# Two-layer conditioned network with LRU and S5 recurrences and latent attention

A Trainium2 kernel in Tile, and a series of changes to it. Each change is traced through the code, then its result is given.

The kernel runs two layers over 1280 columns, stored as eight 128-channel tiles. Weights and activations are split into two float32r parts, and TensorE multiplies the parts into PSUM banks, which ScalarE and VectorE evacuate. `start` forms the conditioning vectors, the normalised input and the first projections, while the generator `s5_turns` prepares powers for the S5 recurrence in between. `recurrences` then interleaves gates, scans and projections, and later phases do the low-rank queries and attention. Large tiles rotate through fixed slot counts, 11 for tag `big` and 16 for tag `far`; tracked reads, writes and slot releases order the engines.

## The inputs

The reference program's inputs, by name, type and shape:

~~~text
x: float32 [1, 1024, 1024]
c: float32 [1, 1024]
ctx: float32 [1, 256, 1024]
c_ctx: float32 [1024]
norm_g: float32 [2, 1024]
mod_w: float32 [2, 1024, 3072]
mod_b: float32 [2, 3072]
ev_w_in: float32 [1, 1024, 3072]
lru_conv_w: float32 [1, 4, 1024]
lru_conv_b: float32 [1, 1024]
lru_wr: float32 [1, 2, 8, 128, 128]
lru_br: float32 [1, 2, 1024]
lru_wi: float32 [1, 2, 8, 128, 128]
lru_bi: float32 [1, 2, 1024]
lru_lam: float32 [1, 2, 1024]
s5_lam_re: float32 [1, 2, 32, 64]
s5_lam_im: float32 [1, 2, 32, 64]
s5_log_dt: float32 [1, 2, 32, 64]
s5_b_re: float32 [1, 2, 32, 64, 16]
s5_b_im: float32 [1, 2, 32, 64, 16]
s5_c_re: float32 [1, 2, 32, 16, 64]
s5_c_im: float32 [1, 2, 32, 16, 64]
s5_d: float32 [1, 32, 16]
s5_glu_w: float32 [1, 512, 512]
s5_glu_b: float32 [1, 512]
ev_w_out: float32 [1, 1536, 1024]
mla_w_in: float32 [1, 1024, 1728]
mla_q_norm: float32 [1, 384]
mla_w_uq: float32 [1, 384, 1536]
mla_kv_norm: float32 [1, 256]
mla_w_ukv: float32 [1, 256, 2048]
mla_w_out: float32 [1, 1024, 1024]
final_g: float32 [1024]
~~~

## The kernel

This version passes the check below. Parts that the changes do not touch are left out, as marked.

~~~python
import math
from contextlib import ExitStack
import numpy as np
import concourse.bass as bass
import concourse.tile as tile
from concourse import mybir
F32 = mybir.dt.float32
F32R = mybir.dt.float32r
AF = mybir.ActivationFunctionType
ALU = mybir.AluOpType
PSUM = bass.MemoryType.PSUM
DRAM = bass.MemoryType.DRAM
NCTX, NLAT, NT = 256, 1024, 1280
BLK = ((0, 256), (256, 512), (768, 512))
SEG = ((0, 256, 1), (256, 1024, 0))
CH, NCH = 8, 160
EXT = NCH + 32
MAGIC = 1.5 * 2.0 ** 23
TWO_PI = float(np.float32(6.283185))
ONE_PI = TWO_PI / 2
INV_2PI = 1.0 / (2.0 * math.pi)
C1 = 6.28125
C2 = float(np.float32(np.round((2 * math.pi - C1) * 2 ** 21) / 2 ** 21))
C3 = 2 * math.pi - C1 - C2
EPS = 1e-6
SCALE = 1.0 / math.sqrt(192.0)
def shape_constants():
# ... lines 28 to 50 left out
    return {
        "ident": ident, "sel": np.tile(np.eye(32, 2, dtype=np.float32), (4, 1)), "kpow": kpow, "tau": tau,
        "dmask": dmask.reshape(128, 16), "rope": rope.astype(np.float32),
    }
BATCH_TURNS = (2, 2, 2, 3, 3, 3, 4, 4, 4, 5, 5, 5, 6, 6, 6, 7)
TURNS = (
# ... lines 57 to 67 left out
Q_ORDER = (8, 0, 1, 9, 2, 3, 10, 4, 5, 11, 6, 7)
ROPE_ORDER = np.concatenate([np.arange(0, 16), np.arange(32, 48), np.arange(16, 32), np.arange(48, 64)])
# ... lines 70 to 73 left out
    def chan(a):
        return a.reshape(*a.shape[:-1], -1, 128)
    def wtiles(w, n=128):
        k, m = w.shape
        return w.reshape(k // 128, 128, m // n, n).transpose(2, 1, 0, 3)
    def states(a):
        return a[0].transpose(0, 2, 1).reshape(128, 32)
# ... lines 81 to 117 left out
class Kernel:
    def __init__(self, ctx, tc, t):
        self.tc, self.nc, self.t = tc, tc.nc, t
        self.const = ctx.enter_context(tc.tile_pool(name="const", bufs=1))
        self.dram = ctx.enter_context(tc.tile_pool(name="dram", bufs=1, space=DRAM))
# ... lines 123 to 126 left out
    def pool(self, name, side="left"):
        return self.tc.alloc_tile_pool(name=name, bufs=1, side=side, reuse_waits="tile")
    def tl(self, pool, shape, tag, bufs, dtype=F32):
        self.n += 1
        return pool.tile(shape, dtype, name=f"{tag}_{self.n}", tag=tag, bufs=bufs)
    def big(self, shape=(128, NT), dtype=F32, name="b"):
        self.n += 1
        return self.slots.tile(list(shape), dtype, name=f"{name}_{self.n}", tag="big", bufs=11)
    def far(self, shape=(128, NT), dtype=F32, name="f"):
        self.n += 1
        return self.rslots.tile(list(shape), dtype, name=f"{name}_{self.n}", tag="far", bufs=16)
    def more(self, shape=(128, NT), dtype=F32, name="m"):
        if self.extra is None:
            return self.big(shape, dtype, name)
        self.n += 1
        return self.extra.tile(list(shape), dtype, name=f"{name}_{self.n}", tag="more", bufs=7)
    def bslot(self, shape=(128, NT), dtype=F32, name="s"):
        self.n += 1
        return self.bp.tile(list(shape), dtype, name=f"{name}_{self.n}", tag="b", bufs=8)
# ... lines 146 to 152 left out
    def split(self, raw, pool, tag, bufs, shape):
        nc = self.nc
        self.n += 1
        hi = pool.tile(shape, F32R, name=f"{tag}_hi_{self.n}", tag=tag + "h", bufs=bufs)
        nc.scalar.copy(hi, raw)
        lo = pool.tile(shape, F32R, name=f"{tag}_lo_{self.n}", tag=tag + "l", bufs=bufs)
        nc.vector.tensor_sub(lo, raw, hi.bitcast(F32))
        return hi, lo
    def weights(self, src, k, n=128):
        return self.weight_parts(self.raw_weights(src, k, n))
    def raw_weights(self, src, k, n=128):
        self.n += 1
        raw = self.wp.tile([128, k, n], F32, name=f"wraw_{self.n}", tag="wraw", bufs=1)
        self.nc.sync.dma_start(raw, src)
        return raw
    def weight_parts(self, raw):
        return self.split(raw, self.wp, "w", 2, list(raw.shape))
    def raw_uk(self, h):
        return self.raw_weights(self.t["w_uk"][h], 2)
    def raw_uv(self, pr):
        return self.raw_weights(self.t["w_uv"][pr], 2, 256)
# ... lines 174 to 184 left out
    def load_const(self, *names):
        nc, t = self.nc, self.t
        for name in names:
            a = self.const.tile(list(t[name].shape), F32, name=f"c_{name}", tag=f"c_{name}")
            nc.sync.dma_start(a, t[name])
            setattr(self, name, a)
    def set_const(self):
        nc, c = self.nc, self.const
        self.ones = c.tile([128, 128], F32, name="ones")
        nc.vector.memset(self.ones, 1.0)
        self.ones_r = c.tile([128, 128], F32R, name="ones_r")
        nc.vector.tensor_copy(self.ones_r, self.ones)
        self.eps = c.tile([128, 1], F32, name="eps")
        nc.vector.memset(self.eps, EPS)
        self.anew = c.tile([128, EXT], F32, name="anew")
        nc.vector.memset(self.anew, 1.0)
        nc.vector.memset(self.anew[0:64, 0:1], 0.0)
        nc.vector.memset(self.anew[64:128, EXT - 1:EXT], 0.0)
        self.half_pi = c.tile([128, 1], F32, name="half_pi")
        nc.vector.memset(self.half_pi, math.pi / 2)
        self.cs = c.tile([128, 8, 32], F32, name="cs")
        nc.vector.memset(self.cs, 0.0)
        nc.scalar.activation(self.cs[:, :, 0:2], self.cT, AF.Silu)
        self.gneg = c.tile([128, 29], F32, name="gneg")
        nc.vector.tensor_scalar(self.gneg, self.gains[:, 0:29], -1.0, None, ALU.mult)
        self.mod = {}
        for layer, part in ((0, 0), (0, 1), (0, 2), (1, 0), (1, 1), (1, 2)):
            self.mod[layer, part] = c.tile([128, 2, 8], F32, name=f"mod{layer}{part}")
    def mod_load(self, runs, alloc):
        nc, t = self.nc, self.t
        tiles = []
        for j in range(4):
            m = alloc([128, 2, 512], name="mw")
            c0 = 0
            for layer, part, k0, nk in runs:
                a = part * 1024 + 128 * k0
                nc.sync.dma_start(m[:, :, c0:c0 + 128 * nk],
                                  t["mod_w"][layer, 256 * j:256 * j + 256, a:a + 128 * nk].rearrange("(a p) c -> p a c", a=2))
                c0 += 128 * nk
            tiles.append(m)
        return tiles
    def mod_unit(self, *a):
        for _ in self.mod_steps(*a):
            pass
    def mod_steps(self, runs, tiles, alloc, tag="s5", bufs=2):
        nc = self.nc
        pm = self.bank([128, 512], tag, bufs)
        for kt in range(8):
            g = 32 * (kt % 4)
            nc.tensor.matmul(pm[g:g + 32, :], self.cs[:, kt, :], tiles[kt // 2][:, kt % 2], start=(kt < 4), stop=(kt >= 4))
        row = alloc([128, 512], name="mrow")
        nc.vector.tensor_copy(row, pm)
        yield
        pt = self.bank([128, 4, 2], tag, bufs)
        for cc in range(4):
            nc.tensor.matmul(pt[:, cc], row[:, 128 * cc:128 * cc + 128], self.sel, start=True, stop=True)
        c0 = 0
        for layer, part, k0, nk in runs:
            for i in range(2):
                nc.vector.tensor_add(self.mod[layer, part][:, i, k0:k0 + nk], pt[:, c0:c0 + nk, i],
                                     self.mod_b[:, layer, part, k0:k0 + nk])
            c0 += nk
    def norm_scale(self, layer, k0, nk):
        sc = self.mod[layer, 1]
        g = self.gneg[:, 8 * layer + k0:8 * layer + k0 + nk]
        for i in range(2):
            self.nc.vector.scalar_tensor_tensor(sc[:, i, k0:k0 + nk], sc[:, i, k0:k0 + nk], 1.0, g, ALU.add, ALU.mult)
    def neg_rstd(self, banks, r, n):
        nc = self.nc
        for ps, s, z in banks:
            nc.scalar.activation(r[:, s:s + z], ps, AF.Ln, bias=self.eps, scale=1.0 / n)
        for ps, s, z in banks:
            e = r[:, s:s + z]
            t = self.row((128, z))
            nc.scalar.activation(e, e, AF.Exp, scale=-0.5)
            nc.scalar.activation(t, e, AF.Square, scale=math.sqrt(0.5 / n))
            nc.vector.scalar_tensor_tensor(t, ps, n * EPS, t, ALU.add, ALU.mult)
            nc.vector.scalar_tensor_tensor(e, t, -1.5, e, ALU.add, ALU.mult)
        return r
    def column_sums(self, acc, n=NT, tag="g", bufs=3):
        blocks = BLK if n == NT else [(s, min(512, n - s)) for s in range(0, n, 512)]
        banks = []
        for s, z in blocks:
            p = self.bank([128, z], tag, bufs)
            self.nc.tensor.matmul(p, self.ones, acc[:, s:s + z], start=True, stop=True)
            banks.append((p, s, z))
        return banks
# ... lines 272 to 289 left out
        nc.vector.tensor_mul(t, t, h)
        nc.vector.scalar_tensor_tensor(e, t, -1.5, e, ALU.add, ALU.mult)
        return e
    def spread(self, rstd, tag="g", bufs=3):
        e, n = rstd
        banks = []
        for s, z in BLK if n == NT else [(s, min(512, n - s)) for s in range(0, n, 512)]:
            p = self.bank([128, z], tag, bufs)
            for a in range(0, z, 128):
                j = (s + a) // 128
                self.nc.tensor.matmul(p[:, a:a + 128], e[:, j:j + 1].to_broadcast([128, 128]), self.ident, start=True, stop=True)
            banks.append((p, s, z))
        return banks
    def s5_turns(self):
        nc, c = self.nc, self.const
        tt, ts, stt = nc.vector.tensor_tensor, nc.vector.tensor_scalar, nc.vector.scalar_tensor_tensor
        LR, LI, LD = self.s5p[:, 0], self.s5p[:, 1], self.s5p[:, 2]
        NP = 19
        sm = self.far([128, 9, 32], name="s5a")
        dt, lr, th, n_, u, den, nr, x1, x2 = (sm[:, i] for i in range(9))
        self.s5_rho, self.s5_u8, self.s5_f = (c.tile([128, *z], F32, name=n)
                                              for n, z in (("s5rho", (32,)), ("s5u8", (32,)), ("s5f", (2, 32))))
        v, w, sn, hs = (self.far([128, 32, NP], name=n) for n in ("s5v", "s5w", "s5sin", "s5half"))
        bc = lambda a: a.unsqueeze(2).to_broadcast([128, 32, NP])
        kk = lambda i: self.kpow[:, i].unsqueeze(1).to_broadcast([128, 32, NP])
        nc.scalar.activation(dt, LD, AF.Exp)
        tt(lr, LR, dt, ALU.mult)
        tt(w, bc(lr), kk(1), ALU.mult)
        nc.scalar.activation(w, w, AF.Exp)
        tt(th, LI, dt, ALU.mult)
        ts(n_, th, INV_2PI, MAGIC, ALU.mult, ALU.add)
        ts(n_, n_, -MAGIC, None, ALU.add)
        stt(u, n_, -C1, th, ALU.mult, ALU.add)
        stt(u, n_, -C2, u, ALU.mult, ALU.add)
        stt(u, n_, -C3, u, ALU.mult, ALU.add)
        ts(u, u, INV_2PI, None, ALU.mult)
        tt(v, bc(u), kk(0), ALU.mult)
        ts(sn, v, MAGIC, -MAGIC, ALU.add, ALU.add)
        tt(v, v, sn, ALU.subtract)
        nc.scalar.activation(hs, v, AF.Sin, scale=ONE_PI)
        nc.scalar.activation(sn, v, AF.Sin, scale=TWO_PI)
        yield
        nc.vector.tensor_copy(self.s5_u8, v[:, :, 18])
        nc.vector.tensor_copy(self.s5_rho, w[:, :, 18])
        tt(hs, hs, hs, ALU.mult)
        ts(hs, hs, -2.0, 1.0, ALU.mult, ALU.add)
        tt(hs, hs, w, ALU.mult)
        tt(sn, sn, w, ALU.mult)
        self.s5pow = self.dram.tile([2, 128, 32 * NP], F32, name="s5pow")
        for i, p in enumerate((hs, sn)):
            nc.gpsimd.dma_start(self.s5pow[i], p.rearrange("p g k -> p (g k)"))
        yield
        ts(nr, hs[:, :, 17], -1.0, None, ALU.add)
        ai = sn[:, :, 17]
        tt(den, LR, LR, ALU.mult)
        tt(x1, LI, LI, ALU.mult)
        tt(den, den, x1, ALU.add)
        nc.vector.reciprocal(den, den)
        tt(x1, nr, LR, ALU.mult)
        tt(x2, ai, LI, ALU.mult)
        tt(x1, x1, x2, ALU.add)
        tt(self.s5_f[:, 0], x1, den, ALU.mult)
        tt(x1, ai, LR, ALU.mult)
        tt(x2, nr, LI, ALU.mult)
        tt(x1, x1, x2, ALU.subtract)
        tt(self.s5_f[:, 1], x1, den, ALU.mult)
    def s5_small(self):
# ... lines 357 to 359 left out
        Pre, Pim = (sp.tile([128, 32, 19], F32, name=n) for n in ("s5pre", "s5pim"))
# ... lines 361 to 363 left out
        ccp = sp.tile([128, 2, 32, 16], F32, name="s5c")
        nc.sync.dma_start(ccp, t["s5bc"][:, 2:4])
        bb = sp.tile([128, 2, 33, 16], F32, name="s5bb")
# ... lines 367 to 378 left out
    def s5_phases(self):
        nc = self.nc
        self.phdr = self.dram.tile([16, 128, 3, 2, NCH], F32, name="phdr")
        for q in range(4):
# ... lines 383 to 392 left out
            for i, a in enumerate((n, v, m)):
                nc.gpsimd.dma_start(self.phdr[4 * q:4 * q + 4, :, i].rearrange("b p g c -> p b (g c)"),
                                  a.rearrange("p (b g) c -> p b (g c)", b=4))
            yield
    def s5_weights(self, Pre, Pim, bb, ccp):
        nc, sp = self.nc, self.sp
        tt, stt = nc.vector.tensor_tensor, nc.vector.scalar_tensor_tensor
        scr = self.s5scr = self.dram.tile([16, 128, 4, 2, 128], F32, name="s5scr")
        seq = self.s5seq = self.dram.tile([32, 16, 256], F32, name="s5seq")
# ... lines 402 to 404 left out
        for Q in range(8):
            gs = slice(4 * Q, 4 * Q + 4)
            if Q % 4 == 0:
                Kt = self.tl(sp, [128, 4, 144], "s5K", 1)
                pads = []
                for k in range(2):
                    p = self.tl(sp, [128, 16, 32], "pad", 2)
                    nc.gpsimd.memset(p, 0.0)
                    hg = slice(4 * Q, 4 * Q + 16)
                    nc.vector.tensor_copy(p[0:64, :, 0:16], bb[0:64, k, hg])
# ... lines 415 to 453 left out
            for g4 in range(4):
                g = 4 * Q + g4
                o = pk[32 * g4:32 * g4 + 32]
                for k in range(2):
                    C = Cs[k][:, g4].rearrange("p m h -> p (m h)")
# ... lines 459 to 471 left out
    def start(self, outs):
        nc, t = self.nc, self.t
        mp = self.pool("mod0")
        mw = lambda shape, name: self.tl(mp, shape, name, 6)
        unit = lambda part, u: ((0, part, 4 * u, 4),)
        xt, xp, self.n0 = [], [], []
        def load_x(n):
            for kt in range(len(xt), len(xt) + n):
                x = self.big([128, NT], name="xT")
                nc.sync.dma_start(x, t["xT"][kt])
                xt.append(x)
        def raw(nt, alloc=None):
            if not alloc:
                return self.raw_weights(t["w_in"][nt], 8)
            r = alloc([128, 8, 128], name="wraw")
            nc.sync.dma_start(r, t["w_in"][nt])
            return r
        GAP = ((0, 256), (258, 512), (770, 512))
        WIDE = ((0, 258), *GAP[1:])
        def products(w, p, src, kt, blocks):
            for b, (s, z) in enumerate(blocks):
                self.mm3(p[b], (w[0][:, kt], w[1][:, kt]), tuple(a[:, s:s + z] for a in src[kt]), kt == 0, kt == 7)
        def pair(ws, src, blocks=BLK):
            ps = [[], []]
            for i in range(10):
                for n, tag in enumerate(("mm", "g")):
                    k = i - 2 * n
                    if k == 0:
                        ps[n] += [self.bank([128, z], tag, 3) for _, z in blocks]
                    if 0 <= k < 8:
                        products(ws[n], ps[n], src, k, blocks)
                yield ps
        def x_parts(kt):
            x = xt[kt]
            hi, lo = (self.far([128, NT + 2], F32R, n) for n in ("xhi", "xlo"))
            for s, z, i in SEG:
                e, g = slice(s, s + z), slice(s + 2 - 2 * i, s + z + 2 - 2 * i)
                nc.scalar.activation(hi[:, g], x[:, e], AF.Copy, scale=sc[:, i, kt:kt + 1])
                nc.vector.scalar_tensor_tensor(lo[:, g], x[:, e], sc[:, i, kt:kt + 1], hi.bitcast(F32)[:, g], ALU.mult, ALU.subtract)
            xp.append((hi, lo))
            sq = self.big([128, NT], name="sq") if kt else acc
            nc.scalar.activation(sq, x, AF.Square)
            if kt:
                nc.vector.tensor_add(acc, acc, sq)
        def normed(kt):
            x = xt[kt]
            for s, z, i in SEG:
                e = slice(s, s + z)
                nc.vector.scalar_tensor_tensor(x[:, e], x[:, e], sc[:, i, kt:kt + 1], rs[:, e], ALU.mult, ALU.mult)
        def n_parts(kt):
            x = xt[kt]
            hi, lo = self.far(dtype=F32R, name="n0hi"), self.far(dtype=F32R, name="n0lo")
            for s, z, i in SEG:
                e = slice(s, s + z)
# ... lines 526 to 529 left out
        by_chunk = lambda a: a.rearrange("p (c j) -> p j c", j=CH)
        def chunks(p, copy, rs=None):
            o = self.big([128, CH, NCH], name="chunks")
            for q, (s, z) in zip(p, BLK):
                d = o[:, ::-1, s // CH:(s + z) // CH]
                if rs is None:
                    copy(d, by_chunk(q[:, 0:z]))
                else:
                    nc.vector.tensor_mul(d, by_chunk(q[:, 0:z]), by_chunk(rs[:, s:s + z]))
            return o
        def shift_of(w):
            p = self.bank([128, 4], "s5", 2)
            for kt in range(8):
                nc.tensor.matmul(p, w[0][:, kt], parts[:, kt], start=kt == 0, stop=False)
                nc.tensor.matmul(p, w[1][:, kt], parts[:, kt], start=False, stop=kt == 7)
            return p
        def bias_of(p, shift):
            bias = self.tl(self.const, [128, 2], "bias0", 2)
            if shift:
                nc.vector.tensor_reduce(bias, p.rearrange("p (a i) -> p i a", a=2), mybir.AxisListType.X, ALU.add)
            else:
                nc.vector.tensor_copy(bias, p)
            return bias
        def put(o, dst, bias):
            for s, z, i in SEG:
                c = slice(s // CH, (s + z) // CH)
                nc.scalar.activation(o[:, :, c], o[:, :, c], AF.Identity, bias=bias[:, i:i + 1])
            nc.gpsimd.dma_start(dst, o)
        with self.tc.manual_schedule():
            self.load_const("s5p", "kpow", "cT", "sel", "mod_b", "gains")
            self.set_const()
            turns = self.s5_turns()
            next(turns)
            m = [self.mod_load(unit(1, 0), mw)]
            raws = [raw(16)]
            load_x(1)
            raws.append(raw(17, self.big))
            load_x(3)
            m.append(self.mod_load(unit(1, 1), mw))
            load_x(4)
            self.load_const("ident")
            self.load_const("tau", "lru", "dmask", "s5d")
            sh, sc = self.mod[0, 0], self.mod[0, 1]
            self.mod_unit(unit(1, 0), m[0], self.row)
            self.norm_scale(0, 0, 4)
            ws = [self.weight_parts(raws[0])]
            acc = self.big([128, NT], name="acc0")
            run = pair(ws, xp, GAP)
            x_parts(0)
            ws.append(self.weight_parts(raws[1]))
            r = raw(18)
            m.append(self.mod_load(unit(0, 0), mw))
            next(run)
            x_parts(1)
            next(run)
            x_parts(2)
            next(turns)
            x_parts(3)
            next(turns, None)
            steps = self.mod_steps(unit(1, 1), m[1], self.row)
            next(steps)
            next(run)
            next(steps, None)
            self.norm_scale(0, 4, 4)
            m.append(self.mod_load(unit(0, 1), mw))
            next(run)
            x_parts(4)
            x_parts(5)
            next(run)
            w2 = [self.split(r, mp, "wx", 2, [128, 8, 128])]
            r = raw(19)
            x_parts(6)
            x_parts(7)
            steps = self.mod_steps(unit(0, 0), m[2], self.row)
            next(run)
            next(steps)
            next(run)
            next(steps, None)
            rs = self.big(name="rs0")
            sums = []
            def sum_of(b):
                s, z = BLK[b]
                p = self.bank([128, z], "s5", 2)
                nc.tensor.matmul(p, self.ones, acc[:, s:s + z], start=True, stop=True)
                sums.append((p, s, z))
            ps = next(run)
            steps = self.mod_steps(unit(0, 1), m[3], self.row)
            next(steps)
            sum_of(1)
            sum_of(2)
            o = [chunks(ps[0], nc.scalar.copy)]
            self.neg_rstd(sums, rs, 1024)
            next(run)
            sum_of(0)
            next(steps, None)
            parts = self.const.tile([128, 8, 2, 2], F32R, name="shparts")
            shT = sh.rearrange("p i k -> p k i")
            nc.vector.tensor_copy(parts[:, :, 0], shT)
            nc.vector.tensor_sub(parts[:, :, 1], shT, parts.bitcast(F32)[:, :, 0])
            for kt in range(8):
                for k in range(2):
                    nc.scalar.copy(xp[kt][k][:, 256:258], parts[:, kt, k])
            self.neg_rstd(sums[2:], rs, 1024)
            ps = next(run)
            o.append(chunks(ps[1], None, rs))
            w2.append(self.split(r, mp, "wx", 2, [128, 8, 128]))
            r = raw(0)
            m.append(self.mod_load(unit(2, 0), mw))
            run = pair(w2, xp, WIDE)
            nc.vector.tensor_mul(o[0][:, ::-1], o[0][:, ::-1], by_chunk(rs))
            normed(0)
            w3 = []
            for i in range(10):
                ps = next(run)
                if i == 1:
                    shifts = [shift_of(w) for w in ws]
                if i == 3:
                    for k in range(2):
                        put(o[k], outs[k], bias_of(shifts[k], True))
                if i == 0:
                    m.append(self.mod_load(unit(2, 1), mw))
                if i < 7:
                    normed(i + 1)
                if i in (3, 6):
                    w3.append(self.weight_parts(r))
                    r = raw(1 if i == 3 else 20)
                if i in (5, 8):
                    next(steps, None)
                if i in (4, 7):
                    steps = self.mod_steps(unit(2, (i - 4) // 3), m[4 + (i - 4) // 3], self.row)
                    next(steps)
                if i >= 2:
                    n_parts(i - 2)
                if i in (7, 9):
                    k = i // 2 - 1
                    bias = bias_of(ps[k - 2][0][:, 256:258], False)
                    o.append(chunks(ps[k - 2], None, rs))
                    put(o[k], outs[k], bias)
            run = pair(w3, self.n0)
            self.lru_prep()
            mp.release()
            self.gp = self.pool("gw")
            self.sp = self.pool("setup")
            self.xa, self.us = {}, {}
            phases = self.s5_phases()
            for i in range(10):
                ps = next(run)
                if i == 1:
                    small = self.s5_small()
                if i < 8:
                    next(phases)
                if i == 7:
                    self.first = [self.tl(self.wp, [128, 8, 128], t, 2, F32R) for t in ("wh", "wl")]
                    nc.scalar.copy(self.first[0], r)
                    nc.vector.tensor_sub(self.first[1], r, self.first[0].bitcast(F32))
                if i in (7, 9):
                    h = i // 2 - 3
                    for b, p in enumerate(ps[h]):
# ... lines 688 to 692 left out
        return self.s5_weights(*small)
    def row(self, shape=(128, 512), name="row"):
        return self.tl(self.rp, list(shape), "row", 2)
    def w_in(self, nts, evacs=()):
        ws = [self.weights(self.t["w_in"][nt], 8) for nt in nts]
        ps = [[self.bank([128, z], tag, 3) for _, z in BLK] for tag, _ in zip(("mm", "g"), nts)]
        def part(w, p, b, kt):
            s, z = BLK[b]
            self.mm3(p[b], (w[0][:, kt], w[1][:, kt]), tuple(a[:, s:s + z] for a in self.n0[kt]), kt == 0, kt == 7)
        if len(nts) == 1:
            for b in range(3):
                for kt in range(8):
                    part(ws[0], ps[0], b, kt)
        else:
            for kt in range(8):
                for w, p in zip(ws, ps):
                    for b in range(3):
                        part(w, p, b, kt)
# ... lines 711 to 714 left out
    def fill(self, n=1):
        for _ in range(n):
            if self.fillers:
                self.raw_in(*self.fillers.pop(0))
    def raw_in(self, nt, out):
        nc = self.nc
        self.w_in((nt,), (self.raw_evac(out),))
    def raw_evac(self, out):
        def evac(p, s, z):
            o = self.row((128, z))
            self.nc.scalar.copy(o, p)
            self.nc.sync.dma_start(out[:, s:s + z], o)
        return evac
    def lru_prep(self):
        nc = self.nc
        lam = self.lru[:, :, 5:7]
        sp = self.big([128, 4, 8, 2], name="lrusp")
        e, s, s2, q = (sp[:, i] for i in range(4))
        tt, ts, stt = nc.vector.tensor_tensor, nc.vector.tensor_scalar, nc.vector.scalar_tensor_tensor
        nc.scalar.activation(e, lam, AF.Abs)
        nc.scalar.activation(e, e, AF.Exp, scale=-1.0)
        ts(s, e, 2.0, None, ALU.add)
        nc.vector.reciprocal(s, s)
        tt(s, s, e, ALU.mult)
        tt(s2, s, s, ALU.mult)
        ts(q, s2, 1.0 / 17, 1.0 / 15, ALU.mult, ALU.add)
        for k in (13, 11, 9, 7, 5, 3, 1):
            tt(q, q, s2, ALU.mult)
            ts(q, q, 1.0 / k, None, ALU.add)
        tt(q, q, s, ALU.mult)
        ts(e, lam, -1.0, 0.0, ALU.mult, ALU.max)
        stt(q, q, 2.0, e, ALU.mult, ALU.add)
        self.lru_s = self.const.tile([128, 2, 8, 2], F32, name="lrus")
        ts(self.lru_s[:, 0], q, -8.0, None, ALU.mult)
        ts(self.lru_s[:, 1], q, 4.0, None, ALU.mult)
    def store(self):
        while self.stores:
            self.nc.sync.dma_start(*self.stores.pop(0))
    def conv_in(self, h, p, b):
        s, z = BLK[b]
# ... lines 755 to 758 left out
    def conv_tap(self, h, i):
        k, d = ((0, -2), (1, -1), (3, 1))[i]
        x, u = self.xa[h], self.us[h][0]
        for s, z, _ in SEG:
            a, b = s + max(0, -d), s + z - max(0, d)
            self.nc.vector.scalar_tensor_tensor(u[:, a:b], x[:, a + d:b + d], self.lru[:, h, k:k + 1], u[:, a:b], ALU.mult, ALU.add)
    def conv_parts(self, h):
        del self.xa[h]
        self.us[h] += self.split_big(self.us[h][0])
# ... lines 768 to 773 left out
    def s5t(self, shape, tag, bufs=1):
        return self.tl(self.sp, shape, tag, bufs)
    def recurrences(self, steps):
# ... lines 777 to 780 left out
        class Head:
            def __init__(x, h):
                x.h, x.r, x.i, x.a, x.raw, x.gw = h, {}, {}, {}, {}, {}
            def U(x, d):
                x.raw[d] = self.tl(self.gp, [128, 2, 128], "gwraw", 2)
                nc.sync.dma_start(x.raw[d], self.t["gate_w"][x.h, :, 2 * d:2 * d + 2])
            def V(x, d):
                x.gw[d] = self.split(x.raw.pop(d), self.gp, "gw", 2, [128, 2, 128])
            def G(x, d, q):
                o = (x.i if q else x.r)[d] = self.big(name="ri"[q])
                hi, lo = self.us[x.h][1:]
                for s, z in BLK:
                    p = self.bank([128, z], "g", 3)
                    self.mm3(p, (x.gw[d][0][:, q], x.gw[d][1][:, q]), (hi[:, s:s + z], lo[:, s:s + z]), True, True)
                    k = 7 + 2 * d + q
                    nc.scalar.activation(o[:, s:s + z], p, AF.Sigmoid, bias=self.lru[:, x.h, k:k + 1])
            def A(x, d):
                x.a[d] = self.big(name="a")
                nc.scalar.activation(x.a[d], x.r[d], AF.Exp, scale=self.lru_s[:, 0, x.h, d:d + 1])
            def H(x, d):
                nc.scalar.activation(x.r[d], x.r[d], AF.Tanh, scale=self.lru_s[:, 1, x.h, d:d + 1])
            def Q(x, d):
                nc.scalar.activation(x.r[d], x.r[d], AF.Sqrt)
            def M(x, d):
                nc.vector.tensor_mul(x.i[d], x.i[d], self.us[x.h][0])
            def B(x, d):
                stt(x.i[d], x.a[d], 1.0, x.i[d], ALU.add, ALU.mult)
            def D(x, d):
                nc.vector.tensor_mul(x.i[d], x.i[d], x.r[d])
            def N(x, d):
                r, a, i = x.r[d], x.a[d], x.i[d]
                if d == 0:
                    scan(r, a, i, 0.0, ALU.mult, ALU.add)
                    if x.h < 7:
                        nc.gpsimd.dma_start(self.mixdr[x.h], x.r.pop(0))
                else:
                    scan(rv(r, 0, NCTX), rv(a, 0, NCTX), rv(i, 0, NCTX), 0.0, ALU.mult, ALU.add)
                    scan(rv(r, NCTX, NLAT), rv(a, NCTX, NLAT), rv(i, NCTX, NLAT), r[:, 0:1], ALU.mult, ALU.add)
            def Y(x):
                if x.h < 7:
                    nc.gpsimd.dma_start(self.mixdr[x.h], x.r.pop(1), accum_op=ALU.add)
                else:
                    nc.vector.tensor_add(x.r[0], x.r[0], x.r.pop(1))
            def C(x, i):
                self.conv_tap(x.h, i)
            def I(x):
                del self.xa[x.h]
                x.hi = self.big([128, NT], F32R, name="hi")
                nc.scalar.copy(x.hi, self.us[x.h][0])
            def O(x):
                lo = self.big([128, NT], F32R, name="lo")
                nc.vector.tensor_sub(lo, self.us[x.h][0], x.hi.bitcast(F32))
                self.us[x.h] += x.hi, lo
        class Batch:
            def __init__(x, b):
                x.b = b
            def l(x):
                w = x.w = self.s5t([128, 5, 2, 128], "s5wt", 2)
                nc.sync.dma_start(w[:, 0:4], self.s5scr[x.b])
                for g in range(2):
                    a = self.s5seq[2 * x.b + g]
# ... lines 842 to 853 left out
            def a(x):
                x.p = [self.bank([128, 2, NCH], "s5", 2) for _ in range(2)]
                for g in range(2):
                    for k in range(2):
                        nc.tensor.matmul(x.p[g][:, k], x.w[:, k, g], x.U[:, g], start=True, stop=True)
            def s(x):
                x.t2 = self.s5t([128, 2, 2, NCH], "t2")
                x.G = self.s5t([128, 2, 2, EXT], "G")
                S = x.G[:, :, :, 0:NCH]
# ... lines 863 to 867 left out
            def r(x):
                H = self.s5t([128, 4 * EXT + 2], "H")
# ... lines 870 to 874 left out
                Hv = H[:, 1:1 + n].rearrange("p (k g c) -> p k g c", k=2, g=2)
                nc.gpsimd.memset(Hv[0:64, :, :, 0:1], 0.0)
                nc.gpsimd.memset(Hv[64:128, :, :, EXT - 1:EXT], 0.0)
                nc.vector.tensor_copy(Hv[64:128, :, :, 0:32], Hv[64:128, :, :, NCH:EXT])
                x.H = Hv[:, :, :, 0:NCH]
            def d(x):
                tt(x.t2, x.ph[:, 1:3], x.H[:, ::-1], ALU.mult)
                R = x.R = x.G[:, :, :, 0:NCH]
                tt(R, x.H, x.ph[:, 0].unsqueeze(1).to_broadcast([128, 2, 2, NCH]), ALU.mult)
                tt(R, R, x.t2, ALU.subtract)
            def o(x):
                self.store()
                p = self.bank([128, 2, NCH], "s5", 2)
                for g in range(2):
                    nc.tensor.matmul(p[:, g], x.w[:, 4, g], x.U[:, g], start=True, stop=False)
                    nc.tensor.matmul(p[:, g], x.w[:, 2, g], x.R[:, 0, g], start=False, stop=False)
                    nc.tensor.matmul(p[:, g], x.w[:, 3, g], x.R[:, 1, g], start=False, stop=True)
                y = self.s5t([128, 2, NCH], "y")
                nc.scalar.copy(y, p)
# ... lines 894 to 897 left out
        gates = [(20 + i, self.gbdr[128 * i:128 * i + 128]) for i in range(4)] + [(8 + h, self.gadr[h]) for h in range(8)]
        tiles = [("gate", *gates.pop(0))]
        for n in range(8):
            tiles += [("head", n + 1, None)] if 0 < n < 7 else [("gate", *gates.pop(0))]
            tiles.append(("gate", *gates.pop(0)))
        tiles += [("gate", *g) for g in gates] + [("glu", i, None) for i in range(4)]
        tiles += [("out", j, None) for j in range(16)]
        class Tiles:
            n, b, n_raw = 0, 0, 1
            raws, ws, ps = [], [self.first], {}
            def load(x):
                if x.n_raw < len(tiles):
# ... lines 910 to 914 left out
            def W(x):
                if x.raws:
                    x.ws.append(self.weight_parts(x.raws.pop(0)))
                    x.load()
            def P(x):
# ... lines 920 to 924 left out
                s, z = BLK[b]
                w = x.ws[0]
                src = {"glu": lambda: x.y, "out": lambda: self.mix[6 * (i % 2):6 * (i % 2) + 6]}.get(kind, lambda: self.n0)()
                if kind != "out" or i % 2 == 0:
# ... lines 929 to 935 left out
                elif kind == "gate":
                    o = self.row((128, z))
                    nc.scalar.activation(o, p, AF.Silu)
                    self.stores.append((out[:, s:s + z], o))
# ... lines 940 to 946 left out
                if x.b == 0:
                    x.n += 1
                    x.ws.pop(0)
            yg, y, g, gb, m, ga = {}, [None] * 4, {}, {}, {}, {}
            def Z(x, i):
                self.store()
                x.yg[i] = self.big(name="yg")
                nc.sync.dma_start(x.yg[i], self.ydr[128 * i:128 * i + 128].rearrange("p j c -> p (j c)"))
# ... lines 955 to 961 left out
            def F(x, h):
                self.store()
                if h < 7:
                    x.m[h] = self.big(name="mixa")
                    nc.sync.dma_start(x.m[h], self.mixdr[h])
                else:
                    x.m[h] = heads[h].r.pop(0)
                x.ga[h] = self.big(name="ga")
                nc.sync.dma_start(x.ga[h], self.gadr[h])
            def S(x, h):
                m, g = x.m.pop(h), x.ga.pop(h)
                nc.vector.tensor_mul(m, m, g)
                self.mix[h] = self.split_big(m, alloc=self.far)
            def J(x, i):
                x.gb[i] = self.big(name="gb")
                nc.sync.dma_start(x.gb[i], self.gbdr[128 * i:128 * i + 128])
            def K(x, i):
                g, gb = x.g.pop(i), x.gb[i].rearrange("p (c j) -> p j c", j=CH)
                nc.vector.tensor_mul(g, g, x.yg.pop(i))
                nc.vector.tensor_mul(gb, g.rearrange("p (j c) -> p j c", j=CH), gb)
            def T(x, i):
                self.mix[8 + i] = self.split_big(x.gb.pop(i), alloc=self.bslot)
            def E(x):
                self.store()
                next(steps, None)
        heads = [Head(h) for h in range(8)]
        batches = [Batch(b) for b in range(16)]
# ... lines 989 to 991 left out
        stream = Tiles()
        def run(w, n):
            k, a, age = w[0], tuple(map(int, w[1:-1])), -1 if w[-1] == "-" else int(w[-1])
            if k in "WPERZXFSJKT":
# ... lines 996 to 1003 left out
        with self.tc.manual_schedule():
            for w in ahead(TURNS[0], "UV"):
                run(w, -1)
            stream.load()
            for _ in range(3):
                stream.P()
            stream.W()
            for n in range(8):
# ... lines 1012 to 1016 left out
                for w in TURNS[min(max(n - 1, 0), 1) + (n == 7)]:
                    run(w, n)
                    if w[0] == "G":
                        while late:
# ... lines 1021 to 1029 left out
    def layer0(self):
        nc, tc = self.nc, self.tc
        dr = lambda name, shape: self.dram.tile(shape, F32, name=name)
# ... lines 1033 to 1070 left out
        def load_xr(dt):
            self.xrs[dt] = self.big([128, NT], name="xr")
            nc.sync.dma_start(self.xrs[dt], self.t["xT"][dt])
# ... lines 1074 to 1091 left out
    def load_x1(self, dt):
        x = self.big(name="n1x")
        self.nc.sync.dma_start(x, self.x1dr[dt])
        return x
# ... lines 1096 to 1113 left out
    def proj1(self, nt, lat, spread=False, alloc=None):
# ... lines 1115 to 1118 left out
        bias = self.wp.tile([128, 2], F32, name=f"bias{nt}", tag="bias", bufs=4)
# ... lines 1120 to 1141 left out
    def low_rank(self, nts, lat, alloc=None):
# ... lines 1143 to 1158 left out
        return os, self.column_sums(acc, n), n
    def normed(self, os, sums, n, g0, alloc):
        nc = self.nc
        r = self.neg_rstd(sums, self.big([128, n], name="rq"), 128 * len(os))
        res = []
        for m, o in enumerate(os):
            nc.vector.scalar_tensor_tensor(o, o, self.gneg[:, g0 + m:g0 + m + 1], r, ALU.mult, ALU.mult)
            res.append(self.split_big(o, n, alloc))
        return res
# ... lines 1168 to 1180 left out
    def layer1(self):
# ... lines 1182 to 1184 left out
        self.gdr = self.dram.tile([8, 128, NLAT], F32, name="gdr")
# ... lines 1186 to 1204 left out
    def gate1(self, h):
        g, bias = self.proj1(6 + h, True)
        self.nc.scalar.activation(g, g, AF.Silu, bias=bias[:, 1:2])
        self.nc.gpsimd.dma_start(self.gdr[h], g)
    def queries(self):
        nc = self.nc
        self.qdr = self.dram.tile([8, 128, NLAT], F32, name="qdr")
        self.qrdr = self.dram.tile([4, 128, NLAT], F32, name="qrdr")
# ... lines 1213 to 1242 left out
    def qraw(self):
        return self.tl(self.at2, [128, NLAT], "qraw", 1)
# ... lines 1245 to 1250 left out
        def part(e):
            nc.scalar.copy(q[0][:, e], raw[:, e])
            nc.vector.tensor_sub(q[1][:, e], raw[:, e], q[0].bitcast(F32)[:, e])
# ... lines 1254 to 1260 left out
        def part_r(e):
            nc.scalar.copy(qr[:, e], raw_r[:, e])
            nc.vector.tensor_sub(qr[other, e], raw_r[other, e], qr.bitcast(F32)[other, e])
        yield [lambda e=e: part_r(e) for e in halves]
        yield q, qr
    def load_gate(self, h):
        sg = self.big([128, NLAT], name="sgl")
        self.nc.sync.dma_start(sg, self.gdr[h])
        return sg, self.big([128, NLAT], name="oh")
# ... lines 1270 to 1291 left out
    def attention(self):
        nc = self.nc
        self.odr = self.dram.tile([8, 128, NLAT], F32, name="odr")
# ... lines 1295 to 1316 left out
            def L(x, e, n):
                x.S[e][n] = self.bank([128, 512], "S", 4)
                products(x.u, e, x.S[e][n], BLK[n][0], 512)
            def C(x):
                c = self.bank([128, 2, 256], "Sc", 1)
                for e in range(2):
                    x.S[e][0] = c[:, e]
                    products(x.u, e, x.S[e][0], 0, 256)
            def T(x, e, n):
                nc.vector.reduce_max(x.sm[e][:, n:n + 1], x.S[e][n], axis=mybir.AxisListType.X)
# ... lines 1327 to 1349 left out
            def R(x, t):
                nc.vector.tensor_sub(x.lo[t], x.pt[t], x.hi[t].bitcast(F32))
# ... lines 1352 to 1357 left out
            def W(x, t):
                for i in range(2):
                    for v in vs[x.u[0] // 2][2 * t + i]:
                        x.weigh(v, x.hi[t][:, i])
            def V(x, t):
                for i in range(2):
                    x.weigh(vs[x.u[0] // 2][2 * t + i][0], x.lo[t][:, i])
# ... lines 1365 to 1374 left out
        with self.tc.manual_schedule():
# ... lines 1376 to 1379 left out
            raw = {}
            def split(n):
                w[n] = self.weight_parts(raw.pop(n))
            made = {}
# ... lines 1384 to 1430 left out
        def load(h):
            raws[h] = self.row()
            nc.sync.dma_start(raws[h], self.odr[h, :, 0:512])
        def part(h):
            self.o_part(0, h, raws.pop(h))
            if h + 2 < 7:
                load(h + 2)
# ... lines 1438 to 1516 left out
        def load(h):
            raws[h] = self.row()
            nc.sync.dma_start(raws[h], self.odr[h, :, 512:1024])
        def part(h):
            self.o_part(1, h, raws.pop(h))
            if h + 2 < 7:
                load(h + 2)
# ... lines 1524 to 1548 left out
    def release(self):
        self.at2.release()
        self.at1.release()
        self.bp.release()
        self.slots.release()
        self.rp.release()
        self.wp.release()
def program(tc, t, upto=None):
    with ExitStack() as ctx:
        k = Kernel(ctx, tc, t)
        for phase in ((k.layer0, k.layer1), (k.attention, k.release)):
            with tc.tile_pool(name="ps", bufs=1, space=PSUM, reuse_waits="tile") as k.ps:
                for step in phase:
                    step()
def kernel(**inputs):
# ... lines 1564 to 1567 left out
    t = {k: nc.dram_tensor(f"in_{k}", a.shape, F32, kind="ExternalInput").ap() for k, a in arrays.items()}
    t["out"] = nc.dram_tensor("out_xT", (8, 128, NLAT), F32, kind="ExternalOutput").ap()
# ... lines 1570 to 1574 left out
~~~

## The check

Each version is built for the chip and then run in the instruction-level simulator with its race detector on. The run must end, and the outputs must be finite and agree with the reference within bounds. A version can fail by a data race (a PSUM bank conflict among them), a semaphore race, a deadlock, NaN or inf, wrong values, a read of memory that it has not written, or a refusal by the build. The simulator fills memory that was never written with NaN and refuses most reads of bytes that still belong to an earlier tile. Tile gives a tile its slot at its first write; tiles of one tag take their slots in the order in which the code first writes them, while other ready work may be reordered; a deadlock over slots is found when the kernel is built.

## Change 1, to the kernel above

~~~diff
--- before.py
+++ after.py
@@ -305,11 +305,11 @@
         tt, ts, stt = nc.vector.tensor_tensor, nc.vector.tensor_scalar, nc.vector.scalar_tensor_tensor
         LR, LI, LD = self.s5p[:, 0], self.s5p[:, 1], self.s5p[:, 2]
         NP = 19
-        sm = self.far([128, 9, 32], name="s5a")
+        sm = self.big([128, 9, 32], name="s5a")
         dt, lr, th, n_, u, den, nr, x1, x2 = (sm[:, i] for i in range(9))
         self.s5_rho, self.s5_u8, self.s5_f = (c.tile([128, *z], F32, name=n)
                                               for n, z in (("s5rho", (32,)), ("s5u8", (32,)), ("s5f", (2, 32))))
-        v, w, sn, hs = (self.far([128, 32, NP], name=n) for n in ("s5v", "s5w", "s5sin", "s5half"))
+        v, w, sn, hs = (self.big([128, 32, NP], name=n) for n in ("s5v", "s5w", "s5sin", "s5half"))
         bc = lambda a: a.unsqueeze(2).to_broadcast([128, 32, NP])
         kk = lambda i: self.kpow[:, i].unsqueeze(1).to_broadcast([128, 32, NP])
         nc.scalar.activation(dt, LD, AF.Exp)
@@ -613,14 +613,21 @@
                 nc.tensor.matmul(p, self.ones, acc[:, s:s + z], start=True, stop=True)
                 sums.append((p, s, z))
             ps = next(run)
-            steps = self.mod_steps(unit(0, 1), m[3], self.row)
-            next(steps)
             sum_of(1)
             sum_of(2)
             o = [chunks(ps[0], nc.scalar.copy)]
             self.neg_rstd(sums, rs, 1024)
             next(run)
             sum_of(0)
+            self.neg_rstd(sums[2:], rs, 1024)
+            ps = next(run)
+            o.append(chunks(ps[1], None, rs))
+            w2.append(self.split(r, mp, "wx", 2, [128, 8, 128]))
+            r = raw(0)
+            m.append(self.mod_load(unit(2, 0), mw))
+            run = pair(w2, xp, WIDE)
+            steps = self.mod_steps(unit(0, 1), m[3], self.row)
+            next(steps)
             next(steps, None)
             parts = self.const.tile([128, 8, 2, 2], F32R, name="shparts")
             shT = sh.rearrange("p i k -> p k i")
@@ -629,30 +636,20 @@
             for kt in range(8):
                 for k in range(2):
                     nc.scalar.copy(xp[kt][k][:, 256:258], parts[:, kt, k])
-            self.neg_rstd(sums[2:], rs, 1024)
-            ps = next(run)
-            o.append(chunks(ps[1], None, rs))
-            w2.append(self.split(r, mp, "wx", 2, [128, 8, 128]))
-            r = raw(0)
-            m.append(self.mod_load(unit(2, 0), mw))
-            run = pair(w2, xp, WIDE)
             nc.vector.tensor_mul(o[0][:, ::-1], o[0][:, ::-1], by_chunk(rs))
             normed(0)
             w3 = []
             for i in range(10):
                 ps = next(run)
-                if i == 1:
-                    shifts = [shift_of(w) for w in ws]
-                if i == 3:
+                if i == 0:
                     for k in range(2):
-                        put(o[k], outs[k], bias_of(shifts[k], True))
-                if i == 0:
+                        put(o[k], outs[k], bias_of(shift_of(ws[k]), True))
                     m.append(self.mod_load(unit(2, 1), mw))
                 if i < 7:
                     normed(i + 1)
-                if i in (3, 6):
+                if i in (2, 5):
                     w3.append(self.weight_parts(r))
-                    r = raw(1 if i == 3 else 20)
+                    r = raw(1 if i == 2 else 20)
                 if i in (5, 8):
                     next(steps, None)
                 if i in (4, 7):
@@ -811,16 +808,13 @@
                 r, a, i = x.r[d], x.a[d], x.i[d]
                 if d == 0:
                     scan(r, a, i, 0.0, ALU.mult, ALU.add)
-                    if x.h < 7:
-                        nc.gpsimd.dma_start(self.mixdr[x.h], x.r.pop(0))
                 else:
                     scan(rv(r, 0, NCTX), rv(a, 0, NCTX), rv(i, 0, NCTX), 0.0, ALU.mult, ALU.add)
                     scan(rv(r, NCTX, NLAT), rv(a, NCTX, NLAT), rv(i, NCTX, NLAT), r[:, 0:1], ALU.mult, ALU.add)
             def Y(x):
+                nc.vector.tensor_add(x.r[0], x.r[0], x.r.pop(1))
                 if x.h < 7:
-                    nc.gpsimd.dma_start(self.mixdr[x.h], x.r.pop(1), accum_op=ALU.add)
-                else:
-                    nc.vector.tensor_add(x.r[0], x.r[0], x.r.pop(1))
+                    nc.gpsimd.dma_start(self.mixdr[x.h], x.r.pop(0))
             def C(x, i):
                 self.conv_tap(x.h, i)
             def I(x):
~~~

The change moves the `s5_turns` scratch tiles from tag `far` to tag `big`, reorders the sums, modulation and bias steps in `start`, and replaces the accumulating DMA into `mixdr` with a vector add and one DMA. Two things are to be checked: whether every `big` slot that `xT` and `acc` need is freed by work not queued behind them, and whether `r[0]` can stay held until `Y` within 11 `big` slots.

Inside `with self.tc.manual_schedule():`, `next(turns)` first writes `sm`, `v`, `w`, `sn` and `hs`, 5 of the 11 `big` slots. `load_x(1)` takes the 6th, `raw(17, self.big)` the 7th, `load_x(3)` the 8th to 10th, and the first tile of `load_x(4)` the 11th. The load of `xt[5]` needs a twelfth.

`xt[0]` to `xt[4]` are still read by `normed`, after `rs` is formed from `acc`. The raw weight is freed by `ws.append(self.weight_parts(raws[1]))`, whose ScalarE copy stands behind the `AF.Square` of `x_parts(0)`, the first write of `acc`; the Trainium skill, "PSUM — Partial Sum Buffer", calls the ScalarE and VectorE queues strict FIFO. The VectorE subtraction needs that copy, and the later `turns` steps that free the scratch queue behind it. `acc`, also `big`, follows `xt[5]`. So all 11 releases wait on `acc`, `acc` on `xt[5]`, and `xt[5]` on a release.

`Y` adds `r[1]` into `r[0]` before its DMA, but those tiles are asked for after `start`, where the circle has already closed.

Verdict: it deadlocks.

Result: the version deadlocked.

~~~text
DeadlockException: Deadlock detected!
Tile xT_21_175 (needed by I-176, InstDMACopy from kernel.py::481) is waiting for a slot of tag 'big' of pool 'L' (bufs=11); all of that tag's slots are held by s5a_1_121, s5half_5_128, s5sin_4_127, s5v_2_125, s5w_3_126, wraw_12_157, xT_11_155, xT_13_159, xT_14_161, xT_15_163, xT_20_173.
If the tiles on a line above must be live at the same time, raise bufs= for their tag or give some of them another tag.
  line 1564, in kernel: with tile.TileContext(nc) as tc:
~~~

## Change 2, to the kernel above

This one passes the check and is taken as given; a later change starts from it.

~~~diff
--- before.py
+++ after.py
@@ -569,6 +569,9 @@
             load_x(4)
             self.load_const("ident")
             self.load_const("tau", "lru", "dmask", "s5d")
+            self.set_const()
+            turns = self.s5_turns()
+            next(turns)
             sh, sc = self.mod[0, 0], self.mod[0, 1]
             self.mod_unit(unit(1, 0), m[0], self.row)
             self.norm_scale(0, 0, 4)
@@ -613,14 +616,21 @@
                 nc.tensor.matmul(p, self.ones, acc[:, s:s + z], start=True, stop=True)
                 sums.append((p, s, z))
             ps = next(run)
-            steps = self.mod_steps(unit(0, 1), m[3], self.row)
-            next(steps)
             sum_of(1)
             sum_of(2)
             o = [chunks(ps[0], nc.scalar.copy)]
             self.neg_rstd(sums, rs, 1024)
             next(run)
             sum_of(0)
+            self.neg_rstd(sums[2:], rs, 1024)
+            ps = next(run)
+            o.append(chunks(ps[1], None, rs))
+            w2.append(self.split(r, mp, "wx", 2, [128, 8, 128]))
+            r = raw(0)
+            m.append(self.mod_load(unit(2, 0), mw))
+            run = pair(w2, xp, WIDE)
+            steps = self.mod_steps(unit(0, 1), m[3], self.row)
+            next(steps)
             next(steps, None)
             parts = self.const.tile([128, 8, 2, 2], F32R, name="shparts")
             shT = sh.rearrange("p i k -> p k i")
@@ -629,30 +639,20 @@
             for kt in range(8):
                 for k in range(2):
                     nc.scalar.copy(xp[kt][k][:, 256:258], parts[:, kt, k])
-            self.neg_rstd(sums[2:], rs, 1024)
-            ps = next(run)
-            o.append(chunks(ps[1], None, rs))
-            w2.append(self.split(r, mp, "wx", 2, [128, 8, 128]))
-            r = raw(0)
-            m.append(self.mod_load(unit(2, 0), mw))
-            run = pair(w2, xp, WIDE)
             nc.vector.tensor_mul(o[0][:, ::-1], o[0][:, ::-1], by_chunk(rs))
             normed(0)
             w3 = []
             for i in range(10):
                 ps = next(run)
-                if i == 1:
-                    shifts = [shift_of(w) for w in ws]
-                if i == 3:
+                if i == 0:
                     for k in range(2):
-                        put(o[k], outs[k], bias_of(shifts[k], True))
-                if i == 0:
+                        put(o[k], outs[k], bias_of(shift_of(ws[k]), True))
                     m.append(self.mod_load(unit(2, 1), mw))
                 if i < 7:
                     normed(i + 1)
-                if i in (3, 6):
+                if i in (2, 5):
                     w3.append(self.weight_parts(r))
-                    r = raw(1 if i == 3 else 20)
+                    r = raw(1 if i == 2 else 20)
                 if i in (5, 8):
                     next(steps, None)
                 if i in (4, 7):
@@ -811,16 +811,13 @@
                 r, a, i = x.r[d], x.a[d], x.i[d]
                 if d == 0:
                     scan(r, a, i, 0.0, ALU.mult, ALU.add)
-                    if x.h < 7:
-                        nc.gpsimd.dma_start(self.mixdr[x.h], x.r.pop(0))
                 else:
                     scan(rv(r, 0, NCTX), rv(a, 0, NCTX), rv(i, 0, NCTX), 0.0, ALU.mult, ALU.add)
                     scan(rv(r, NCTX, NLAT), rv(a, NCTX, NLAT), rv(i, NCTX, NLAT), r[:, 0:1], ALU.mult, ALU.add)
             def Y(x):
+                nc.vector.tensor_add(x.r[0], x.r[0], x.r.pop(1))
                 if x.h < 7:
-                    nc.gpsimd.dma_start(self.mixdr[x.h], x.r.pop(1), accum_op=ALU.add)
-                else:
-                    nc.vector.tensor_add(x.r[0], x.r[0], x.r.pop(1))
+                    nc.gpsimd.dma_start(self.mixdr[x.h], x.r.pop(0))
             def C(x, i):
                 self.conv_tap(x.h, i)
             def I(x):
~~~

## Change 3, on top of change 2

~~~diff
--- before.py
+++ after.py
@@ -569,9 +569,6 @@
             load_x(4)
             self.load_const("ident")
             self.load_const("tau", "lru", "dmask", "s5d")
-            self.set_const()
-            turns = self.s5_turns()
-            next(turns)
             sh, sc = self.mod[0, 0], self.mod[0, 1]
             self.mod_unit(unit(1, 0), m[0], self.row)
             self.norm_scale(0, 0, 4)
~~~

The change removes the second `set_const` call and the second start of `s5_turns`, so the earlier constants and generator serve the rest of `start`. Two things are to be checked: whether everything the first `set_const` and `next(turns)` read is loaded before them, and whether the `far` scratch tiles of that generator are released before `x_parts` needs their slots.

The first statement of the block is `self.load_const("s5p", "kpow", "cT", "sel", "mod_b", "gains")`. The remaining `set_const` reads `self.cT` for `cs` and `self.gains` for `gneg`; its other tiles come from memsets or from `self.ones`, and the `self.mod` tiles are not written there. The first step of `s5_turns` reads `self.s5p` and `self.kpow`. All four inputs have their DMA issued earlier, and the tracked read after write makes each reader wait. `sh, sc` now come from the only `self.mod` set, which `mod_steps` fills.

The scratch tiles hold 5 of the 16 `far` slots. `x_parts(0)` to `x_parts(2)` bring the count to 11, then `next(turns)` runs the second step; `x_parts(3)` makes 13, and `next(turns, None)` runs the generator to its end. `x_parts(4)` makes 15, so the second tile of `x_parts(5)` is the first to need a release. All five scratch tiles have their last reads ahead of `x_parts(4)`: VectorE operations and the two `self.s5pow[i]` DMAs, none of which needs a new `far` slot. The five releases cover the 21 tiles in 16 slots.

Verdict: it passes the check.

Result: the version passed the check.

## Change 4, on top of change 3

~~~diff
--- before.py
+++ after.py
@@ -305,7 +305,7 @@
         tt, ts, stt = nc.vector.tensor_tensor, nc.vector.tensor_scalar, nc.vector.scalar_tensor_tensor
         LR, LI, LD = self.s5p[:, 0], self.s5p[:, 1], self.s5p[:, 2]
         NP = 19
-        sm = self.far([128, 9, 32], name="s5a")
+        sm = self.big([128, 9, 32], name="s5a")
         dt, lr, th, n_, u, den, nr, x1, x2 = (sm[:, i] for i in range(9))
         self.s5_rho, self.s5_u8, self.s5_f = (c.tile([128, *z], F32, name=n)
                                               for n, z in (("s5rho", (32,)), ("s5u8", (32,)), ("s5f", (2, 32))))
~~~

The change takes the small `s5_turns` scratch tile `sm` from tag `big` instead of tag `far`, leaving the other four scratch tiles in `far`. Two things are to be checked: whether `acc` and each `sq` in `x_parts` get a `big` slot while `sm` is held until the last `s5_turns` step, and whether `xhi` and `xlo` get `far` slots in their new order.

`sm` is 288 elements per partition, inside a `big` slot of `NT` = 1280. It takes 1 of 11 slots, the eight `xt` tiles and `raw(17, self.big)` make 10, and `acc` makes 11, so none of them waits. `ws.append(self.weight_parts(raws[1]))` stands between `x_parts(0)` and `x_parts(1)`; its copy and subtraction are the raw weight's only readers, and their end gives the first `sq` a slot. Each following `sq` can reuse that slot once `nc.vector.tensor_add(acc, acc, sq)` of the preceding `x_parts` is done, and that add needs no later ScalarE work. `next(turns, None)` after `x_parts(3)` ends the use of `sm`.

In `far`, `v`, `w`, `sn` and `hs` hold 4 of 16 slots, and the twelve parts of `x_parts(0)` to `x_parts(5)` fill the rest. `x_parts(6)` and `x_parts(7)` need four releases. The four scratch tiles are last read by `turns` steps and `self.s5pow[i]` DMAs issued before `x_parts(4)`, so exactly four slots come free without waiting on the tiles that need them.

Verdict: it passes the check.

Result: the version passed the check.
